# A change to a kernel

A Trainium2 kernel in raw Bass. Each change is traced through the code before it is run; then its result is given, and at the end why.

## The inputs

From the reference program:

~~~python
D_MODEL = 1024
BATCH = 1
SEQ = 2048
DEPTH = 2
N_META = 16
N_MIXERS = 2
N_CONV_LAYERS = (DEPTH + 1) // 2
N_GLA_LAYERS = DEPTH // 2
DN_ALPHA = (2 * DEPTH) ** 0.25
DN_BETA = (8 * DEPTH) ** -0.25
LN_EPS = 1e-5
RMS_EPS = 1e-6
CONV_CH = D_MODEL
CONV_TAPS = 31
CONV_IN = 3 * CONV_CH
GLA_HEADS = 4
GLA_DK = D_MODEL // 2
GLA_DV = D_MODEL
GLA_HK = GLA_DK // GLA_HEADS
GLA_HV = GLA_DV // GLA_HEADS
GLA_GATE_RANK = 16
GLA_TAU = 16.0
GLA_CHUNK = 64
GLA_IN = 2 * GLA_DK + 2 * GLA_DV + GLA_GATE_RANK
DEPTH_2 = 1
D_MIX = D_MODEL
D_ATTN = D_MIX // 2
D_POOL = D_MIX - D_ATTN
HEAD_DIM = 64
N_Q_HEADS = D_ATTN // HEAD_DIM
N_KV_HEADS = 2
Q_PER_KV = N_Q_HEADS // N_KV_HEADS
D_KV = N_KV_HEADS * HEAD_DIM
WINDOW = 128
BLOCK = 128
N_BUCKETS = 32
MAX_DISTANCE = 128
POOL_WINDOWS = (2, 4, 8, 16)
N_POOL_GROUPS = len(POOL_WINDOWS)
POOL_GROUP = D_POOL // N_POOL_GROUPS
D_IN = 2 * D_ATTN + 2 * D_KV + 2 * D_POOL
EPS = 1e-6
NEG = -1e30
_drawn_inputs = setup_inputs
def setup_inputs(seed=0):
    out = dict(first_inputs(seed))
    for name, value in second_inputs(seed + 1).items():
        if name != "x":
            out[name + "_2"] = value
    return out
def setup_inputs(seed=0):
    import zlib
    import numpy as np
    out = dict(_drawn_inputs(seed))
    spreads = {}
    factors = {'conv_b_in': 8.0,
     'conv_b_dw': 8.0,
     'conv_norm_g': 8.0,
     'conv_norm_b': 8.0,
     'conv_b_out': 2.975,
     'gla_b_a': 8.0,
     'gla_norm_g': 8.0,
     'attn_sink_2': 8.0}
    for name, (base, spread) in spreads.items():
        noise = np.random.default_rng([zlib.crc32(name.encode()), seed]).standard_normal(out[name].shape)
        drawn = base * np.exp(spread * noise) if base else spread * noise
        out[name] = __import__('jax').numpy.asarray(drawn.astype(out[name].dtype))
    for name, factor in factors.items():
        out[name] = (out[name] * factor).astype(out[name].dtype)
    return out
~~~

## The kernel

This version passes the check below. Parts that the changes do not touch are left out, as marked.

~~~python
from contextlib import ExitStack
import numpy as np
import concourse.bass as bass
from concourse import mybir
F32 = mybir.dt.float32
F16 = mybir.dt.float16
ACT = mybir.ActivationFunctionType
ALU = mybir.AluOpType
P = 128
D = 1024
KT = D // P
SEQ = 2048
META = 16
L = META + SEQ
DEPTH = 2
ALPHA = (2 * DEPTH) ** 0.25
LN_EPS = 1e-5
# ... lines 18 to 20 left out
WS = 256.0
# ... lines 22 to 26 left out
class Mem:
    def __init__(self, nc, ctx, stage):
        self.nc, self.ctx, self.stage = nc, ctx, stage
# ... lines 30 to 34 left out
    def sb(self, name, shape, dt=F32):
        return self.ctx.enter_context(self.nc.sbuf_tensor(f"{self.stage}_{name}", shape, dt))
    def ps(self, name, shape, dt=F32):
        return self.ctx.enter_context(self.nc.psum_tensor(f"{self.stage}_{name}", shape, dt))
    def sem(self, name):
        self.sems.append(self.nc.alloc_semaphore(name=f"{self.stage}_{name}"))
        return self.sems[-1]
class Ahead:
    def __init__(self, nc):
        self.nc, self.sem, self.count = nc, nc.alloc_semaphore(name="loaded_ahead"), 0
    def load(self, sp, dst, src):
        sp.dma_start(dst, src).then_inc(self.sem, 16)
        self.count += 16
def w_out_room(H):
    return H[:, :, :].rearrange("p k n -> p (k n)").bitcast(F32)[:, 0:KT * D].rearrange("p (k n) -> p k n", k=KT)
def w_out_rows(w_out):
    return w_out.rearrange("(k p) n -> p k n", p=P)
def three_pass(nc, out, w_hi, w_lo, x_hi, x_lo, first, last):
    nc.tensor.matmul(out, w_hi, x_hi, start=first, stop=False)
    nc.tensor.matmul(out, w_hi, x_lo, start=False, stop=False)
    return nc.tensor.matmul(out, w_lo, x_hi, start=False, stop=last)
def conv_mix(nc, ahead, next_w, xT, conv_w, conv_prm, gate_z, H_hi, H_lo, C):
    with ExitStack() as ctx:
        m = Mem(nc, ctx, "cm")
        NW = 3 * P
        xs = C[:, :].rearrange("p (k n) -> p k n", k=KT)
        ws = m.sb("w_stage", [P, KT * NW])
        w_hi = m.sb("w_hi", [P, 2, KT, NW], F16)
        w_lo = m.sb("w_lo", [P, 2, KT, NW], F16)
        prm = m.sb("prm", [P, KT * NPRM])
# ... lines 65 to 68 left out
        ident = m.sb("ident", [P, P])
        glu = m.sb("glu", [P, 2, HALO + L])
        sig = m.sb("sig", [P, 2, TW[0]])
        sz = m.sb("sz", [P, 2, TW[0]])
# ... lines 73 to 77 left out
        s_prm = m.sem("prm_loaded")
        s_wh = m.sem("w_hi_done")
        s_wl = m.sem("w_lo_done")
# ... lines 81 to 83 left out
        s_id, s_diag, s_pt, s_fin = m.sem("ident"), m.sem("diagonals"), m.sem("pe_taps_psum"), m.sem("pe_taps_added")
# ... lines 85 to 94 left out
        def loop(eng, step, last=None):
# ... lines 96 to 124 left out
                def split_w(j, b):
                    act.wait_ge(s_w, 16 * (j + 1))
                    nc.scalar.activation(w_hi[:, b].rearrange("p k n -> p (k n)"), ws[:, :], ACT.Copy,
                                         scale=WS).then_inc(s_wh, 1)
# ... lines 129 to 180 left out
            def _(pool):
                nc.gpsimd.memset(ident[:, :], 0.0).then_inc(s_id, 1)
                pool.wait_ge(s_id, 1)
                nc.gpsimd.affine_select(out=ident[:, :], in_=ident[:, :], compare_op=ALU.not_equal, fill=1.0, base=0,
                                        pattern=[[-1, P]], channel_multiplier=1).then_inc(s_id, 1)
# ... lines 186 to 214 left out
                def split_w(j, b):
                    dve.wait_ge(s_wh, j + 1)
                    nc.vector.scalar_tensor_tensor(out=w_lo[:, b].rearrange("p k n -> p (k n)"), in0=ws[:, :], scalar=WS,
                                                   in1=w_hi[:, b].rearrange("p k n -> p (k n)"), op0=ALU.mult,
                                                   op1=ALU.subtract).then_inc(s_wl, 1)
# ... lines 220 to 264 left out
        self.T, self.u = T, u
# ... lines 266 to 271 left out
        self.first = 0 if self.fixed and self.s == 0 else self.s * P + (META - P)
# ... lines 273 to 278 left out
NS = 1 + SEQ // P
LAST = NS - 1
GROUP = 4 * P
# ... lines 282 to 299 left out
def group_f32(M, k, T, start=None):
    c0, w = group_cols(T)
    start = c0 if start is None else start
    return span(M, start + k * L, w)
def group_split(M, k, T, first=0, n=None, start=None):
    c0, w = group_cols(T)
    start = c0 if start is None else start
    n = w if n is None else n
    M16 = M.bitcast(F16)
    return span(M16, (start + k * L) * 2 + first, n), span(M16, (start + k * L) * 2 + (w + first), n)
def row_cols(H, row, h, first=None):
    first = row.first if first is None else first
# ... lines 312 to 314 left out
def out_layer(nc, ahead, next_loads, stage, rows_in, vecs, rows_out, M, H_hi, H_lo, conv=None, pre_g=None,
              gain=None):
    g_dram, b_dram, bias_dram = vecs
    with ExitStack() as ctx:
        m = Mem(nc, ctx, stage)
        w_hi = m.sb("w_hi", [P, KT, D], F16)
        w_lo = m.sb("w_lo", [P, KT, D], F16)
        w_in = w_out_room(H_hi)
        loaded = ahead.count
        t = m.sb("rows", [P, 4, D])
        g_bc, b_bc = m.sb("g_bc", [P, D]), m.sb("b_bc", [P, D])
        bias_bc = m.sb("bias_bc", [P, D]) if bias_dram is not None else None
        pg_bc = m.sb("pre_g_bc", [P, D]) if pre_g is not None else None
        hn = m.sb("normed", [P, 2, D]) if pre_g is not None else None
        st = m.sb("bn_stats", [P, 2, 12])
        mv = m.sb("mean_var", [P, 2, 2])
        sd = m.sb("std", [P, 2, 3])
        s2 = m.sb("rms", [P, 2, 3])
        ident = m.sb("ident", [P, P])
        eps = m.sb("eps", [P, 3])
        po = [[m.ps(f"out{b}{h}", [P, 512]) for h in range(2)] for b in range(2)]
        pt = [m.ps(f"tr{h}", [P, 512]) for h in range(2)]
        LT = 2 if pre_g is None else 4
        ROUNDS = 2
        s_wh, s_wl = m.sem("w_hi_done"), m.sem("w_lo_done")
        s_vec, s_const, s_bias = m.sem("vectors_loaded"), m.sem("constants_set"), m.sem("bias_scaled")
        s_in = [m.sem(f"rows_loaded{q}") for q in range(4)]
        s_xb = m.sem("bias_added")
        s_mm = m.sem("out_psum")
        s_t = m.sem("residual_sum")
        s_bn = m.sem("bn_stats_done")
        s_mv = m.sem("mean_var_done")
        s_sd = m.sem("std_done")
        s_rs = m.sem("rstd_done")
        s_nm = m.sem("neg_mean_rstd_done")
        s_u = m.sem("normalized")
        s_g = m.sem("times_g")
        s_h = m.sem("h_done")
        s_st = [m.sem(f"h_stored{q}") for q in range(4)]
        s_tr, s_th, s_tl = m.sem("transposed"), m.sem("h_hi_done"), m.sem("h_lo_done")
# ... lines 355 to 366 left out
            prm = m.sb("norm_prm", [P, 2 * KT])
            ones = m.sb("ones_over_d", [P, P])
            rstd = m.sb("rstd", [P, GROUP])
            sl = m.sb("silu", [P, 2, GROUP])
            sz = m.sb("silu_z", [P, 2, GROUP])
            p_mu, p_e2 = m.ps("mean", [P, GROUP]), m.ps("mean_of_squares", [P, GROUP])
            c_sq, c_e2 = m.sem("c_squared"), m.sem("c_sums_added")
            c_msq, c_var, c_sd, c_rs = m.sem("c_mean_sq"), m.sem("c_var"), m.sem("c_std"), m.sem("c_rstd")
            c_d, c_n, c_sl, c_m = m.sem("c_centred"), m.sem("c_normed"), m.sem("c_silu"), m.sem("c_gated")
            c_hi, c_lo = m.sem("c_hi"), m.sem("c_lo")
# ... lines 377 to 394 left out
        with nc.Block() as block:
# ... lines 396 to 404 left out
                def load_gate(T, ks):
                    c0, w = group_cols(T)
                    for k in ks:
                        if not (is_meta(T) and k < 2):
                            sp.wait_ge(c_m, (T + 1) * KT + (k - 1))
                        z = gate_z[k]
                        sp.dma_start(sz[:, k % 2, 0:w], span(z, c0, w)).then_inc(c_sz[k % 2], 16)
# ... lines 412 to 483 left out
                def stats(T):
                    w = group_cols(T)[1]
                    act.wait_ge(c_e2, (T + 1) * KT + KT)
                    if not is_meta(T):
                        act.wait_ge(c_n, (T + 1) * KT)
                    nc.scalar.activation(rstd[:, 0:w], p_mu[:, 0:w], ACT.Square).then_inc(c_msq, 1)
                    act.wait_ge(c_var, T + 2)
                    nc.scalar.activation(rstd[:, 0:w], rstd[:, 0:w], ACT.Sqrt, bias=eps[:, 2:3]).then_inc(c_sd, 1)
# ... lines 492 to 548 left out
            def _(pe):
                def stats(T):
                    w = group_cols(T)[1]
                    for k in range(KT):
                        pe.wait_ge(s_const, NCONST)
                        if k == 0 and not is_meta(T):
                            pe.wait_ge(c_d, (T + 1) * KT)
                        nc.tensor.matmul(p_mu[:, 0:w], ones[:, :], group_f32(M, k, T), start=(k == 0), stop=(k == KT - 1))
                        pe.wait_ge(c_sq, (T + 1) * KT + (k + 1))
                        nc.tensor.matmul(p_e2[:, 0:w], ones[:, :], sl[:, k % 2, 0:w], start=(k == 0),
                                         stop=(k == KT - 1)).then_inc(c_e2, 1)
                def step(row):
                    if row.fixed and row.s == -1:
                        conv_part(stats, lambda T, ks: None, row)
                    if row.ok():
# ... lines 564 to 568 left out
                        for h in range(2):
                            for k in range(KT):
# ... lines 571 to 574 left out
                                mm = three_pass(nc, po[b][h][0:n, :], x_hi, x_lo, w_hi[:, k, cols], w_lo[:, k, cols],
# ... lines 576 to 579 left out
                    if old.ok():
                        n = old.n
                        src = t[0:n, old.r] if pre_g is None else hn[0:n, old.r % 2]
                        pe.wait_ge(s_h if pre_g is None else s_hn, old.s + 1)
                        for h in range(2):
# ... lines 585 to 587 left out
                            for q in range(4):
                                mm = nc.tensor.transpose(pt[h][:, q * P:q * P + n], src[:, (4 * h + q) * P:(4 * h + q + 1) * P],
# ... lines 590 to 593 left out
            def _(dve):
# ... lines 595 to 599 left out
                def stats(T):
                    w = group_cols(T)[1]
                    dve.wait_ge(c_e2, (T + 2) * KT)
                    dve.wait_ge(c_msq, T + 2)
                    nc.vector.tensor_tensor(rstd[:, 0:w], p_e2[:, 0:w], rstd[:, 0:w], ALU.subtract).then_inc(c_var, 1)
                    dve.wait_ge(c_sd, T + 2)
                    nc.vector.reciprocal(rstd[:, 0:w], rstd[:, 0:w]).then_inc(c_rs, 1)
                def tiles(T, ks):
# ... lines 608 to 622 left out
                    for k in ks:
                        n = (T + 1) * KT + k
                        hi, lo = group_split(M, k, T)
# ... lines 626 to 630 left out
                def step(row):
                    if row.ok():
# ... lines 633 to 638 left out
                        for h in range(2):
                            xh = x[:, h * 512:h * 512 + 512]
# ... lines 641 to 646 left out
                    if prev.ok():
                        h_ = t[0:prev.n, prev.r]
                        dve.wait_ge(s_vec, 16 * NVEC)
                        if row.ok():
                            dve.wait_ge(s_bn, 2 * row.s + 2)
                        dve.wait_ge(s_u, prev.s + 1)
                        nc.vector.tensor_tensor(h_, h_, g_bc[0:prev.n, :], ALU.mult).then_inc(s_g, 1)
                    if row.ok():
                        if not prev.ok():
                            dve.wait_ge(s_bn, 2)
                        nc.vector.bn_aggr(mv[0:n, b, :], st[0:n, b, :]).then_inc(s_mv, 1)
                        dve.wait_ge(s_sd, row.s + 1)
                        nc.vector.reciprocal(sd[0:n, b, 1:2], sd[0:n, b, 0:1]).then_inc(s_rs, 1)
                        dve.wait_ge(s_rs, row.s + 1)
                        nc.vector.scalar_tensor_tensor(out=sd[0:n, b, 2:3], in0=mv[0:n, b, 0:1], scalar=-1.0,
                                                       in1=sd[0:n, b, 1:2], op0=ALU.mult, op1=ALU.mult).then_inc(s_nm, 1)
                    if pre_g is not None:
                        o = row.plus(-3)
                        if o.ok():
                            q = o.r % 2
                            dve.wait_ge(s_sd2, o.s + 1)
                            nc.vector.reciprocal(s2[0:o.n, q, 2:3], s2[0:o.n, q, 1:2]).then_inc(s_rs2, 1)
                            dve.wait_ge(s_rs2, o.s + 1)
                            nc.vector.scalar_tensor_tensor(out=hn[0:o.n, q], in0=t[0:o.n, o.r], scalar=s2[0:o.n, q, 2:3],
                                                           in1=pg_bc[0:o.n, :], op0=ALU.mult, op1=ALU.mult).then_inc(s_hn, 1)
                    old = row.plus(-LT)
                    if old.ok():
                        for h in range(2):
                            dve.wait_ge(s_th, 2 * old.s + (h + 1))
                            nc.vector.tensor_tensor(row_cols(H_lo, old, h),
                                                    pt[h][:, :].rearrange("p (k n) -> p k n", k=4)[:, :, 0:old.n],
# ... lines 678 to 683 stand in the diff
TAU = 16.0
BLK = 32
NB = P // BLK
NG = 1 + SEQ // GROUP
NCH = 1 + SEQ // P
NPIECE = 512
QK_PIECES, VR_PIECES = KT * 2 * DK // NPIECE, KT * 2 * DV // NPIECE
PIECES = QK_PIECES + VR_PIECES
VSLOTS = 5
def spread(ap, n):
    return bass.AP(ap.tensor, ap.offset, [list(x) for x in ap.ap] + [[0, n]])
def spread_mid(ap, n):
    d = [list(x) for x in ap.ap]
    return bass.AP(ap.tensor, ap.offset, d[:-1] + [[0, n]] + d[-1:])
def chunks(G):
    return [(0, 0, META)] if G == 0 else [(4 * G - 3 + u, u * P, P) for u in range(4)]
def past(n):
    return None if isinstance(n, int) and n <= 0 else n
def gla_slot(M, i):
    first = (3 + i // 3) * L + i % 3 * NPIECE
    return M[:, first:first + NPIECE]
def gla_first_loads(M, w_heads, w_a):
    src = [w_a[:, h * NPIECE:(h + 1) * NPIECE] for h in range(2)]
    src += [w_heads[0, :, q * NPIECE:(q + 1) * NPIECE] for q in range(PIECES)]
    return [(gla_slot(M, i), x) for i, x in enumerate(src)]
def gla_mix(nc, ahead, next_w, w_heads, w_gate, M, H_hi, H_lo):
    with ExitStack() as ctx:
        m = Mem(nc, ctx, "gm")
        wqk = [m.sb("wqk_hi", [P, KT, 2 * DK], F16), m.sb("wqk_lo", [P, KT, 2 * DK], F16)]
        wvr = [m.sb("wvr_hi", [P, KT, 2 * DV], F16), m.sb("wvr_lo", [P, KT, 2 * DV], F16)]
# ... lines 714 to 732 left out
        og = m.sb("gated", [P, DV])
        ss = m.sb("o_stats", [P, 3])
        mask = m.sb("mask", [P, P])
        ident = m.sb("ident", [P, P])
        cst = m.sb("consts", [P, 3])
        zero, one, eps = cst[:, 0:1], cst[:, 1:2], cst[:, 2:3]
        loaded = ahead.count
# ... lines 740 to 745 left out
        s_wh, s_wl, s_wg = m.sem("w_hi_done"), m.sem("w_lo_done"), m.sem("gate_w_loaded")
# ... lines 747 to 751 left out
        s_lg, s_q, s_k = m.sem("logit_psum"), m.sem("q_psum"), m.sem("k_psum")
        s_x, s_ab, s_e, s_ln = m.sem("logit"), m.sem("abs"), m.sem("exp_abs"), m.sem("log1p")
        s_g, s_bm = m.sem("log_sigmoid"), m.sem("decay_rel")
        s_sc, s_sd = m.sem("scan"), m.sem("block_logs")
# ... lines 756 to 758 left out
        s_vr, s_v, s_re, s_rl, s_rg, s_rs = (m.sem("vr_psum"), m.sem("v_done"), m.sem("r_exp"), m.sem("r_log"),
# ... lines 760 to 782 left out
        def mixed(hd, c, n):
            T, u = (c - 1) // 4, (c - 1) % 4
            c0, w = group_cols(T) if c else (0, META)
# ... lines 786 to 801 left out
        def pairs(s):
            R = [(s - 1,) + c for c in chunks(s - 1)] if s >= 1 else []
            V = [(s,) + c for c in chunks(s)] if s < NG else []
# ... lines 805 to 814 left out
                def load(hd, qs):
                    for q in qs:
                        sp.wait_ge(s_wl, hd * PIECES + (2 if q < WIDE_PIECES + 2 else q + 1))
                        sp.dma_start(wst[:, q % 2, :], cols(hd, q, q + 1)).then_inc(s_w[q % 2], 16)
# ... lines 819 to 1213 left out
HD = 64
QT = D // 2 // P
BAND = 3 * P
NBLK = SEQ // P
HEADS = 2 * QT
PITCH = 4 * P
WCOLS = KT * 2 * P
def band(n):
    first, last = max(n - 1, 0), min(n + 1, NBLK - 1)
# ... lines 1223 to 1231 left out
    first = (QT + i) * L if i < 4 else (QT + i - 2) * L + WCOLS // 2
# ... lines 1233 to 1240 left out
        w = [m.sb("w_hi", [P, 2, KT, P], F16), m.sb("w_lo", [P, 2, KT, P], F16)]
        kT = m.sb("kT", [P, SEQ])
        v = m.sb("v", [P, NBLK, P])
        bias = m.sb("bias", [P, HEADS * BAND])
# ... lines 1245 to 1249 left out
        sg = m.sb("gate", [P, 2, GROUP])
        sb = m.sb("scores", [P, 2, 2, BAND])
# ... lines 1252 to 1254 left out
        og = m.sb("gated", [P, GROUP])
        mx, nm, sm, es, ri = (m.sb(x, [P, 2, 2]) for x in ("max", "neg_max", "sum", "sink_exp", "rsum"))
        ident = m.sb("ident", [P, P])
        one = m.sb("one", [P, 1])
        loaded = ahead.count
# ... lines 1260 to 1265 left out
        s_wh, s_wl = m.sem("w_hi_done"), m.sem("w_lo_done")
        s_in, s_c = m.sem("small_loaded"), m.sem("constants")
        s_bp, s_bs, s_bo, s_bias = m.sem("bias_psum"), m.sem("bias_rows"), m.sem("bias_copied"), m.sem("bias_loaded")
        s_nsk = m.sem("neg_sink")
        s_kp, s_kT, s_vp, s_v = m.sem("k_psum"), m.sem("kT_done"), m.sem("v_psum"), m.sem("v_done")
        s_q, s_g, s_qe = m.sem("q_psum"), m.sem("gate_psum"), m.sem("qT_done")
        s_ge, s_gl, s_gs, s_sg = m.sem("gate_exp"), m.sem("gate_log"), m.sem("gate_sigmoid"), m.sem("gate_silu")
        s_og, s_hi, s_lo = m.sem("gated"), m.sem("mixed_hi"), m.sem("mixed_lo")
        s_s, s_pt, s_pv, s_ot = m.sem("scores_psum"), m.sem("probsT_psum"), m.sem("o_psum"), m.sem("oT_psum")
        s_ad, s_mx, s_nm, s_ed = m.sem("biased"), m.sem("max"), m.sem("neg_max"), m.sem("sink_minus_max")
# ... lines 1276 to 1297 left out
                def load(p):
                    for h in range(2):
                        sp.wait_ge(s_wl, 2 * p + (h + 1))
                        cols = slice(h * (WCOLS // 2), (h + 1) * (WCOLS // 2))
                        src = w_tiles[p, :, cols] if isinstance(p, int) else \
                            w_tiles[bass.ds(p, 1), :, cols].rearrange("a p n -> (a p) n")
                        sp.dma_start(wst[:, h, :], src).then_inc(s_w[h], 16)
# ... lines 1305 to 1312 left out
                def tile(p, last):
                    if not last:
                        load(p + 1)
                loop(sp, tile)
            @block.gpsimd
            def _(pool):
                nc.gpsimd.memset(ident[:, :], 0.0).then_inc(s_c, 1)
                nc.gpsimd.memset(one[:, :], 1.0).then_inc(s_c, 1)
                pool.wait_ge(s_c, 2)
                nc.gpsimd.affine_select(out=ident[:, :], in_=ident[:, :], compare_op=ALU.not_equal, fill=1.0, base=0,
                                        pattern=[[-1, P]], channel_multiplier=1).then_inc(s_c, 1)
# ... lines 1324 to 1353 left out
                def gate(g, par):
                    act.wait_ge(s_g, g + 1)
                    if (x := past(g - 1)) is not None:
                        act.wait_ge(s_og, x)
                    nc.scalar.activation(sg[:, par, :], p_g[:, :], ACT.Exp, scale=-1.0 / WS).then_inc(s_ge, 1)
                    act.wait_ge(s_ge, g + 1)
                    nc.scalar.activation(sg[:, par, :], sg[:, par, :], ACT.Ln, bias=one[:, :]).then_inc(s_gl, 1)
                    act.wait_ge(s_gl, g + 1)
                    nc.scalar.activation(sg[:, par, :], sg[:, par, :], ACT.Exp, scale=-1.0).then_inc(s_gs, 1)
# ... lines 1363 to 1515 left out
                def gate(g, par):
                    dve.wait_ge(s_gs, g + 1)
                    x = sg[:, par, :]
                    nc.vector.scalar_tensor_tensor(out=x, in0=p_g[:, :], scalar=1.0 / WS, in1=x, op0=ALU.mult,
                                                   op1=ALU.mult).then_inc(s_sg, 1)
# ... lines 1521 to 1554 left out
                def gated(p, T):
                    g = p * 4 + T
                    dve.wait_ge(s_ot, 4 * g + 4)
                    dve.wait_ge(s_sg, g + 1)
                    if (x := past(g)) is not None:
                        dve.wait_ge(s_hi, x)
                        dve.wait_ge(s_lo, x)
                    nc.vector.tensor_tensor(og[:, :], p_ot[:, :], sg[:, T % 2, :], ALU.mult).then_inc(s_og, 1)
# ... lines 1563 to 1596 left out
def pool_mix(nc, ahead, next_w, w_pool_in, pool_w, pool_scale, edges, M, H_hi, H_lo):
    G = len(WINDOWS)
    NE = sum(w - 1 for w in WINDOWS)
    NT = SEQ // GROUP
    WIDE = SEQ + 2 * MARGIN
# ... lines 1602 to 1604 left out
        w = [m.sb("w_hi", [P, 2, KT, 2 * P], F16), m.sb("w_lo", [P, 2, KT, 2 * P], F16)]
        ub = m.sb("u", [P, 2, WIDE])
        sa, sc = m.sb("sums_a", [P, WIDE]), m.sb("sums_b", [P, WIDE])
        sg = m.sb("gate", [P, 2, SEQ])
        og = m.sb("gated", [P, GROUP])
        pw = m.sb("pool_w", [P, G, P])
        ps = m.sb("pool_scale", [P, G])
# ... lines 1612 to 1617 left out
        s_wh, s_wl = m.sem("w_hi_done"), m.sem("w_lo_done")
        s_in, s_c, s_ps = m.sem("small_loaded"), m.sem("constants"), m.sem("scale_done")
        s_u, s_ue, s_g = m.sem("u_psum"), m.sem("u_done"), m.sem("gate_psum")
# ... lines 1621 to 1624 left out
        loaded = ahead.count
# ... lines 1626 to 1635 left out
            def _(sp):
                sp.dma_start(pw[:, :, :], pool_w.rearrange("g c d -> c g d")).then_inc(s_in, 16)
                sp.dma_start(ps[:, :], pool_scale).then_inc(s_in, 16)
                sp.dma_start(ed[:, :], bass.AP(edges.tensor, edges.offset, [[0, P], [1, NE]])).then_inc(s_in, 16)
                for g in range(1, G):
                    for h in range(2):
                        if g >= 2:
                            sp.wait_ge(s_wl, 2 * g + h - 1)
                        sp.dma_start(wst[:, h, :], w_pool_in[g, :, h * (WCOLS // 2):(h + 1) * (WCOLS // 2)]).then_inc(s_w[h], 16)
                sp.wait_ge(s_g, NT * G)
                ahead.load(sp, w_out_room(H_hi), w_out_rows(next_w))
            @block.gpsimd
            def _(pool):
                nc.gpsimd.memset(one[:, :], 1.0).then_inc(s_c, 1)
                for side in (0, MARGIN + SEQ):
                    nc.gpsimd.memset(ub[:, :, side:side + MARGIN], 0.0).then_inc(s_c, 1)
# ... lines 1652 to 1782 left out
def final_layer(nc, ahead, post_g, rows_in, rows_out, M, H_hi):
    with ExitStack() as ctx:
        m = Mem(nc, ctx, "fo")
        w_hi, w_lo = m.sb("w_hi", [P, KT, D], F16), m.sb("w_lo", [P, KT, D], F16)
        w_in = w_out_room(H_hi)
        loaded = ahead.count
        t = m.sb("rows", [P, 2, D])
# ... lines 1790 to 1801 left out
        def rows(dram, i, first):
            return dram[first + i * P:first + (i + 1) * P, :] if isinstance(i, int) else dram[bass.ds(first + i * P, P), :]
        with nc.Block() as block:
            @block.sync
            def _(sp):
# ... lines 1807 to 1809 left out
                def tile(i, b, j=0, last=False):
                    sp.wait_ge(s_r, i + 1)
                    sp.dma_start(rows(rows_out, i, 0), t[:, b, :]).then_inc(s_out[b], 16)
                    if not last:
                        sp.wait_ge(s_out[b], 16 * j + 16)
                        sp.dma_start(t[:, b, :], rows(rows_in, i + 2, META)).then_inc(s_in[b], 16)
# ... lines 1816 to 1824 left out
            def _(pool):
                nc.gpsimd.memset(eps[:, :], EPSS).then_inc(s_c, 1)
# ... lines 1827 to 1833 left out
            def _(act):
# ... lines 1835 to 1838 left out
                def tile(i, b, j):
                    act.wait_ge(s_mm, i + 1)
                    if (v := past(i - 1)) is not None:
                        act.wait_ge(s_r, v)
                    for h in range(2):
                        nc.scalar.activation(y[:, b, h * 512:(h + 1) * 512], po[b][h][:, :], ACT.Square,
                                             accum_out=ss[:, b, h:h + 1]).then_inc(s_sq, 1)
                    act.wait_ge(s_su, i + 1)
                    nc.scalar.activation(ss[:, b, 2:3], ss[:, b, 2:3], ACT.Sqrt, scale=1.0 / D, bias=eps[:, :]).then_inc(s_rt, 1)
                body(act, tile)
            @block.tensor
            def _(pe):
                def at(T, u):
# ... lines 1852 to 1854 left out
                    for h in range(2):
                        for k in range(KT):
                            hi, lo = group_split(M, k, T, P * u, P)
# ... lines 1858 to 1860 left out
                            mm = three_pass(nc, po[u % 2][h][:, :], hi, lo, w_hi[:, k, cols], w_lo[:, k, cols], k == 0,
# ... lines 1862 to 1869 left out
            def _(dve):
                for k in range(KT):
                    dve.wait_ge(s_wh, k + 1)
                    nc.vector.scalar_tensor_tensor(out=w_lo[:, k, :], in0=w_in[:, k, :], scalar=WS, in1=w_hi[:, k, :],
                                                   op0=ALU.mult, op1=ALU.subtract).then_inc(s_wl, 1)
                dve.wait_ge(s_v, 16)
                def tile(i, b, j):
                    dve.wait_ge(s_sq, 2 * i + 2)
                    if (v := past(i - 1)) is not None:
                        dve.wait_ge(s_rs, v)
                    nc.vector.tensor_tensor(ss[:, b, 2:3], ss[:, b, 0:1], ss[:, b, 1:2], ALU.add).then_inc(s_su, 1)
                    dve.wait_ge(s_rt, i + 1)
                    nc.vector.reciprocal(ss[:, b, 3:4], ss[:, b, 2:3]).then_inc(s_rs, 1)
                    dve.wait_ge(s_rs, i + 1)
                    for h in range(2):
                        c = slice(h * 512, h * 512 + 512)
                        nc.vector.scalar_tensor_tensor(out=y[:, b, c], in0=po[b][h][:, :], scalar=ss[:, b, 3:4], in1=g_bc[:, c],
                                                       op0=ALU.mult, op1=ALU.mult).then_inc(s_y, 1)
                    dve.wait_ge(s_in[b], 16 * j + 16)
                    dve.wait_ge(s_y, 2 * i + 2)
                    nc.vector.tensor_tensor(t[:, b, :], t[:, b, :], y[:, b, :], ALU.add).then_inc(s_r, 1)
                body(dve, tile)
def program(nc, xT, x_rows, conv_w, conv_prm, norm_prm, conv_w_out, conv_b_out, ln_g, ln_b, gla_w, gla_w_a, gla_w_gate,
            gla_gain, gla_w_out, pre_g, w_kv, w_attn, onehot, rel_bias, sink, w_pool, pool_w, pool_scale, edges, w_out,
            post_g, out):
    gate_z = nc.dram_tensor("gate_z", (KT, P, L), F32, kind="Internal").ap()
    h1 = nc.dram_tensor("h1_rows", (L, D), F32, kind="Internal").ap()
    h2 = nc.dram_tensor("h2_rows", (L, D), F32, kind="Internal").ap()
    copies = nc.dram_tensor("bias_copies", (HEADS, (P + 1) * PITCH), F32, kind="Internal").ap()
    with ExitStack() as ctx:
        H_hi = ctx.enter_context(nc.sbuf_tensor("H_hi", [P, KT, L], F16))
        H_lo = ctx.enter_context(nc.sbuf_tensor("H_lo", [P, KT, L], F16))
# ... lines 1902 to 1909 stand in the diff
        attn_mix(nc, ahead, w_pool[0], w_attn, onehot, rel_bias, sink, copies, M, H_hi, H_lo)
        pool_mix(nc, ahead, w_out, w_pool, pool_w, pool_scale, edges, M, H_hi, H_lo)
        final_layer(nc, ahead, post_g, h2, out, M, H_hi)
def k_major(w):
    return w.reshape(KT, P, -1).transpose(1, 0, 2).reshape(P, -1)
def bucket_onehot():
    rel = np.arange(PITCH) - (2 * P - 1)
    n = np.abs(rel)
    nf = np.maximum(n, 1).astype(np.float32)
    large = 8 + (np.log(nf / np.float32(8)) / np.float32(np.log(16.0)) * np.float32(8)).astype(np.int32)
    bucket = np.where(rel > 0, 16, 0) + np.where(n < 8, n, np.minimum(large, 15))
    bucket = np.where(n <= P, bucket, 32)
    return (np.arange(33)[:, None] == bucket[None]).astype(np.float32)
def layout(i):
# ... lines 1924 to 1927 left out
    norm_prm = np.stack([i["conv_norm_g"][0].reshape(KT, P), i["conv_norm_b"][0].reshape(KT, P)], 1)
    q, k, v, r, a = np.split(i["gla_w_in"][0], [GH * DK, 2 * GH * DK, 2 * GH * DK + D, 2 * GH * DK + 2 * D], 1)
    part = lambda w, j, n: w[:, j * n:(j + 1) * n]
    gla_w = np.stack([np.concatenate([k_major(np.concatenate([part(q, j, DK), part(k, j, DK)], 1)),
# ... lines 1932 to 1945 left out
    return dict(
# ... lines 1947 to 1949 left out
        gla_w=gla_w, gla_w_a=w_a.reshape(P, -1), gla_w_gate=w_gate, gla_gain=i["gla_norm_g"][0].reshape(2, P).T,
# ... lines 1951 to 1969 left out
~~~

## The check

Each version is built for the chip and then run in the instruction-level simulator with its race detector on. The run must end, and the outputs must be finite and agree with the reference within bounds. A version can fail by a data race, a semaphore race, a deadlock, NaN or inf, wrong values, a read of memory that it has not written, or a refusal by the build. The simulator fills memory that was never written with NaN and refuses most reads of bytes that still belong to an earlier tile. The race detector takes semaphore waits and drains, with what follows from them, as order. Queue order serves between TensorE's matmuls and transposes, except in the row-tile case below; on another engine it does not order a compute instruction's write after an earlier compute instruction's read, whatever the distance. It also counts as data races, when nothing orders them, two engines on one PSUM bank and 32-partition quadrant, reads included; two matmuls from different row tiles of one tiling mode into one bank and quadrant; and two Pool instructions in which different Q7 cores both read or both write the same 16 partitions, the cores being counted from each operand's start partition. A wait on an engine's compute instruction covers its earlier compute instructions. Most reads of SBUF or PSUM bytes last written under another tensor's name are refused, padding included.

## Change 1, to the kernel above

~~~diff
--- before.py
+++ after.py
@@ -678,6 +678,357 @@
                                                     row_cols(H_hi, old, h), ALU.subtract).then_inc(s_tl, 1)
                     conv_part(stats, tiles2, row)
                 row_loop(dve, step, LT, ROUNDS)
+def conv_out(nc, ahead, next_loads, rows_in, vecs, rows_out, norm_prm, gate_z, M, H_hi, H_lo):
+    g_dram, b_dram, bias_dram = vecs
+    with ExitStack() as ctx:
+        m = Mem(nc, ctx, "co")
+        R = 3
+        GROUPS = ((0, META + 2 * P), (META + 2 * P, 2 * P)) + tuple((META + g * GROUP, GROUP) for g in range(1, SEQ // GROUP))
+        GROUP_OF = (0,) * 3 + (1,) * 2 + (2,) * 4 + (3,) * 4 + (4,) * 4
+        STATS = {0: 2, 3: 3, 7: 4}
+        NORMS = {0: (1, range(KT)), 1: (2, range(4)), 2: (2, range(4, 8)), 4: (3, range(4)), 5: (3, range(4, 8)),
+                 8: (4, range(4)), 9: (4, range(4, 8))}
+        UNITS = {0: (1, range(KT))}
+        UNITS.update({4 * T + u - 7: (T, range(2 * u, 2 * u + 2)) for T in (2, 3, 4) for u in range(4)})
+        w_hi = m.sb("w_hi", [P, KT, D], F16)
+        w_lo = m.sb("w_lo", [P, KT, D], F16)
+        w_in = w_out_room(H_hi)
+        loaded = ahead.count
+        t = m.sb("rows", [P, 4, D])
+        g_bc, b_bc, bias_bc = m.sb("g_bc", [P, D]), m.sb("b_bc", [P, D]), m.sb("bias_bc", [P, D])
+        st = m.sb("bn_stats", [P, 2, 12])
+        mv = m.sb("mean_var", [P, 2, 2])
+        sd = m.sb("std", [P, 2, 3])
+        eps = m.sb("eps", [P, 2])
+        ident = m.sb("ident", [P, P])
+        ones = m.sb("ones_over_d", [P, P])
+        prm = m.sb("norm_prm", [P, 2 * KT])
+        sq = m.sb("c_squares", [P, 2, GROUP])
+        sl = m.sb("silu", [P, R, GROUP])
+        sz = m.sb("silu_z", [P, R, GROUP])
+        po = [[m.ps(f"out{b}{h}", [P, 512]) for h in range(2)] for b in range(2)]
+        pt = [m.ps(f"tr{h}", [P, 512]) for h in range(2)]
+        p_mu, p_e2 = m.ps("mean", [P, GROUP]), m.ps("mean_of_squares", [P, GROUP])
+        M16 = M.bitcast(F16)
+        s_wh, s_wl = m.sem("w_hi_done"), m.sem("w_lo_done")
+        s_vec, s_bv, s_prm = m.sem("vectors_loaded"), m.sem("bias_loaded"), m.sem("prm_loaded")
+        s_ones, s_id, s_eps, s_bias = m.sem("ones_set"), m.sem("ident_set"), m.sem("eps_set"), m.sem("bias_scaled")
+        s_in = [m.sem(f"rows_loaded{q}") for q in range(4)]
+        s_st = [m.sem(f"h_stored{q}") for q in range(4)]
+        s_xb, s_mm, s_t, s_bn, s_mv = (m.sem("bias_added"), m.sem("out_psum"), m.sem("residual_sum"), m.sem("bn_stats_done"),
+                                       m.sem("mean_var_done"))
+        s_sd, s_rs, s_nm, s_u, s_g, s_h = (m.sem("std_done"), m.sem("rstd_done"), m.sem("neg_mean_rstd_done"), m.sem("normalized"),
+                                           m.sem("times_g"), m.sem("h_done"))
+        s_lg, s_lh = m.sem("last_times_g"), m.sem("last_h_done")
+        s_tr, s_th, s_tl = m.sem("transposed"), m.sem("h_hi_done"), m.sem("h_lo_done")
+        c_sq, c_e2 = m.sem("c_squared"), m.sem("c_sums_added")
+        c_msq, c_var, c_sd, c_rs = m.sem("c_mean_sq"), m.sem("c_var"), m.sem("c_std"), m.sem("c_rstd")
+        c_d, c_n, c_sl, c_m = m.sem("c_centred"), m.sem("c_normed"), m.sem("c_silu"), m.sem("c_gated")
+        c_hi, c_lo = m.sem("c_hi"), m.sem("c_lo")
+        c_sz = [m.sem(f"siluz_loaded{q}") for q in range(R)]
+        def n_of(s):
+            return META if s == 0 else P
+        def first_of(s):
+            return 0 if s == 0 else META + (s - 1) * P
+        def dram_rows(dram, s):
+            return dram[first_of(s):first_of(s) + n_of(s), :]
+        def tile(s):
+            return t[0:n_of(s), s % 4]
+        def c_tile(T, k):
+            return M[:, k * L + GROUPS[T][0]:k * L + sum(GROUPS[T])]
+        def c_half(T, k, lo, first=0, n=None):
+            c0, w = GROUPS[T]
+            first += 2 * (k * L + c0) + lo * w
+            return M16[:, first:first + (w if n is None else n)]
+        def units(eng, s):
+            T, ks = UNITS.get(s, (0, ()))
+            for k in ks:
+                eng(T, k)
+        def wait_h(eng, s):
+            if s == LAST:
+                eng.wait_ge(s_lh, 2)
+            else:
+                eng.wait_ge(s_h, s + 1)
+        with nc.Block() as block:
+            @block.sync
+            def _(sp):
+                def load_row(s):
+                    if s >= 4:
+                        sp.wait_ge(s_st[s % 4], 16 * (s // 4))
+                        sp.wait_ge(s_tr, 2 * (s - 4) + 2)
+                    sp.dma_start(tile(s), dram_rows(rows_in, s)).then_inc(s_in[s % 4], 16)
+                def load_gate(T, k):
+                    n, (c0, w) = T * KT + k, GROUPS[T]
+                    if n >= R:
+                        sp.wait_ge(c_m, n - R + 1)
+                    sp.dma_start(sz[:, n % R, 0:w], gate_z[k][:, c0:c0 + w]).then_inc(c_sz[n % R], 16)
+                def store_row(s):
+                    wait_h(sp, s)
+                    sp.dma_start(dram_rows(rows_out, s), tile(s)).then_inc(s_st[s % 4], 16)
+                def vector(buf, v, sem):
+                    sp.dma_start(buf[:, :], bass.AP(v.tensor, v.offset, [[0, P], [1, D]])).then_inc(sem, 16)
+                sp.dma_start(prm[:, :], norm_prm).then_inc(s_prm, 16)
+                for k in range(R):
+                    load_gate(0, k)
+                vector(bias_bc, bias_dram, s_bv)
+                for s in range(3):
+                    load_row(s)
+                for k in range(R, KT):
+                    load_gate(0, k)
+                vector(g_bc, g_dram, s_vec)
+                vector(b_bc, b_dram, s_vec)
+                for s in range(NS + 1):
+                    units(load_gate, s)
+                    if s >= 2:
+                        store_row(s - 2)
+                    if 3 <= s + 2 < NS and s + 2 < 4:
+                        load_row(s + 2)
+                    if 4 <= s + 1 < NS:
+                        load_row(s + 1)
+                    if s == LAST - 2:
+                        sp.wait_ge(s_mm, 2 * (LAST - 3))
+                        for dst, src in next_loads:
+                            ahead.load(sp, dst, src)
+                store_row(LAST)
+                for q in range(4):
+                    sp.wait_ge(s_st[q], 16 * len(range(q, NS, 4)))
+            @block.gpsimd
+            def _(pool):
+                nc.gpsimd.memset(ones[:, :], 1.0 / D).then_inc(s_ones, 1)
+                nc.gpsimd.memset(ident[:, :], 0.0).then_inc(s_id, 1)
+                pool.wait_ge(s_id, 1)
+                nc.gpsimd.affine_select(out=ident[:, :], in_=ident[:, :], compare_op=ALU.not_equal, fill=1.0, base=0,
+                                        pattern=[[-1, P]], channel_multiplier=1).then_inc(s_id, 1)
+                def add_bias(s):
+                    if s == 0:
+                        pool.wait_ge(s_bias, 1)
+                    pool.wait_ge(s_in[s % 4], 16 * (s // 4) + 16)
+                    nc.gpsimd.tensor_tensor(tile(s), tile(s), bias_bc[0:n_of(s), :], ALU.add).then_inc(s_xb, 1)
+                def gate(T, k):
+                    n, w = T * KT + k, GROUPS[T][1]
+                    pool.wait_ge(c_sl, n + 1)
+                    pool.wait_ge(c_sz[n % R], 16 * (n // R) + 16)
+                    nc.gpsimd.tensor_tensor(sl[:, n % R, 0:w], sl[:, n % R, 0:w], sz[:, n % R, 0:w], ALU.mult).then_inc(c_m, 1)
+                def low(T, k):
+                    n, w = T * KT + k, GROUPS[T][1]
+                    pool.wait_ge(c_hi, n + 1)
+                    nc.gpsimd.tensor_tensor(c_half(T, k, 1), sl[:, n % R, 0:w], c_half(T, k, 0), ALU.subtract).then_inc(c_lo, 1)
+                def gated(T, ks):
+                    for i, k in enumerate(ks):
+                        gate(T, k)
+                        if i:
+                            low(T, ks[i - 1])
+                    if len(ks):
+                        low(T, ks[-1])
+                def scale_shift(s):
+                    if s == 0:
+                        pool.wait_ge(s_vec, 16 * 2)
+                    pool.wait_ge(s_u, s + 1)
+                    nc.gpsimd.tensor_tensor(tile(s), tile(s), g_bc[0:n_of(s), :], ALU.mult).then_inc(s_g, 1)
+                    pool.wait_ge(s_g, s + 1)
+                    nc.gpsimd.tensor_tensor(tile(s), tile(s), b_bc[0:n_of(s), :], ALU.add).then_inc(s_h, 1)
+                gated(0, range(KT))
+                add_bias(0)
+                for s in range(NS):
+                    gated(*UNITS.get(s, (0, ())))
+                    if s >= 1:
+                        scale_shift(s - 1)
+                    if s + 1 < NS:
+                        add_bias(s + 1)
+            @block.scalar
+            def _(act):
+                nc.scalar.preload_act_table_set("sqrt_and_others")
+                act.wait_ge(s_eps, 2)
+                def square(T, k):
+                    if T >= 1 and k == 0:
+                        act.wait_ge(c_var, T)
+                    elif T >= 1 or k >= 2:
+                        act.wait_ge(c_e2, T * KT + k - 1)
+                    nc.scalar.activation(sq[:, k % 2, 0:GROUPS[T][1]], c_tile(T, k), ACT.Square).then_inc(c_sq, 1)
+                def mean_square(T):
+                    w = GROUPS[T][1]
+                    act.wait_ge(c_e2, T * KT + KT)
+                    nc.scalar.activation(sq[:, 0, 0:w], p_mu[:, 0:w], ACT.Square).then_inc(c_msq, 1)
+                    act.wait_ge(c_var, T + 1)
+                    nc.scalar.activation(p_e2[:, 0:w], p_e2[:, 0:w], ACT.Sqrt, bias=eps[:, 1:2]).then_inc(c_sd, 1)
+                def silu(T, k):
+                    n, w = T * KT + k, GROUPS[T][1]
+                    act.wait_ge(c_n, n + 1)
+                    if n == 0:
+                        act.wait_ge(s_prm, 16)
+                    if n >= R:
+                        act.wait_ge(c_lo, n - R + 1)
+                    nc.scalar.activation(sl[:, n % R, 0:w], c_tile(T, k), ACT.Silu, scale=prm[:, 2 * k:2 * k + 1],
+                                         bias=prm[:, 2 * k + 1:2 * k + 2]).then_inc(c_sl, 1)
+                def high(T, k):
+                    n, w = T * KT + k, GROUPS[T][1]
+                    act.wait_ge(c_m, n + 1)
+                    nc.scalar.activation(c_half(T, k, 0), sl[:, n % R, 0:w], ACT.Copy).then_inc(c_hi, 1)
+                def gated(T, ks, beside=None):
+                    for i, k in enumerate(ks):
+                        if i == 0:
+                            silu(T, k)
+                        if i + 1 < len(ks):
+                            silu(T, ks[i + 1])
+                        high(T, k)
+                        if beside:
+                            beside(k)
+                def split_w(h):
+                    for k in range(KT):
+                        c = slice(h * 512, h * 512 + 512)
+                        nc.scalar.activation(w_hi[:, k, c], w_in[:, k, c], ACT.Copy, scale=WS).then_inc(s_wh, 1)
+                def next_squares(k):
+                    for i in ((2 * k - 8, 2 * k - 7) if k >= 4 else ()):
+                        square(1, i)
+                for k in range(KT):
+                    square(0, k)
+                act.wait_ge(ahead.sem, loaded)
+                split_w(0)
+                mean_square(0)
+                act.wait_ge(s_bv, 16)
+                nc.scalar.activation(bias_bc[:, :], bias_bc[:, :], ACT.Copy, scale=1.0 / ALPHA).then_inc(s_bias, 1)
+                gated(0, range(KT), next_squares)
+                split_w(1)
+                mean_square(1)
+                for s in range(NS + 2):
+                    gated(*UNITS.get(s, (0, ())))
+                    if s >= 2:
+                        n, first = n_of(s - 2), first_of(s - 2)
+                        for h in range(2):
+                            act.wait_ge(s_tr, 2 * (s - 2) + h + 1)
+                            nc.scalar.activation(H_hi[:, 4 * h:4 * h + 4, first:first + n],
+                                                 pt[h][:, :].rearrange("p (k n) -> p k n", k=4)[:, :, 0:n], ACT.Copy).then_inc(s_th, 1)
+                    if s < NS:
+                        n, b = n_of(s), s % 2
+                        act.wait_ge(s_mv, s + 1)
+                        nc.scalar.activation(sd[0:n, b, 0:1], mv[0:n, b, 1:2], ACT.Sqrt, bias=eps[0:n, 0:1]).then_inc(s_sd, 1)
+                        act.wait_ge(s_nm, s + 1)
+                        nc.scalar.activation(tile(s), tile(s), ACT.Identity, scale=sd[0:n, b, 1:2],
+                                             bias=sd[0:n, b, 2:3]).then_inc(s_u, 1)
+                    if s in STATS:
+                        for k in range(KT):
+                            square(STATS[s], k)
+                        mean_square(STATS[s])
+            @block.tensor
+            def _(pe):
+                def stats(T):
+                    w = GROUPS[T][1]
+                    if T:
+                        pe.wait_ge(c_n, T * KT)
+                    else:
+                        pe.wait_ge(s_ones, 1)
+                    for k in range(KT):
+                        nc.tensor.matmul(p_mu[:, 0:w], ones[:, :], c_tile(T, k), start=(k == 0), stop=(k == KT - 1))
+                        pe.wait_ge(c_sq, T * KT + k + 1)
+                        nc.tensor.matmul(p_e2[:, 0:w], ones[:, :], sq[:, k % 2, 0:w], start=(k == 0),
+                                         stop=(k == KT - 1)).then_inc(c_e2, 1)
+                def transposes(s):
+                    n = n_of(s)
+                    for h in range(2):
+                        if s == LAST:
+                            pe.wait_ge(s_lh, h + 1)
+                        elif h == 0:
+                            pe.wait_ge(s_h, s + 1)
+                        if s:
+                            pe.wait_ge(s_th, 2 * s + h - 1)
+                            pe.wait_ge(s_tl, 2 * s + h - 1)
+                        for q in range(4):
+                            c = (4 * h + q) * P
+                            mm = nc.tensor.transpose(pt[h][:, q * P:q * P + n], tile(s)[:, c:c + P], ident[0:n, 0:n])
+                        mm.then_inc(s_tr, 1)
+                stats(0)
+                stats(1)
+                for s in range(NS + 2):
+                    if s < NS:
+                        T, n = GROUP_OF[s], n_of(s)
+                        pe.wait_ge(c_lo, (T + 1) * KT)
+                        for h in range(2):
+                            if s >= 2:
+                                pe.wait_ge(s_t, 2 * (s - 2) + h + 1)
+                            for k in range(KT):
+                                if s == 0:
+                                    pe.wait_ge(s_wl, h * KT + k + 1)
+                                at = first_of(s) - GROUPS[T][0]
+                                c = slice(h * 512, h * 512 + 512)
+                                mm = three_pass(nc, po[s % 2][h][0:n, :], c_half(T, k, 0, at, n), c_half(T, k, 1, at, n),
+                                                w_hi[:, k, c], w_lo[:, k, c], k == 0, k == KT - 1)
+                            mm.then_inc(s_mm, 1)
+                    if s == 2:
+                        pe.wait_ge(s_id, 2)
+                    if s >= 2:
+                        transposes(s - 2)
+                    if s in STATS:
+                        stats(STATS[s])
+            @block.vector
+            def _(dve):
+                def split_w(h):
+                    for k in range(KT):
+                        c = slice(h * 512, h * 512 + 512)
+                        dve.wait_ge(s_wh, h * KT + k + 1)
+                        nc.vector.scalar_tensor_tensor(out=w_lo[:, k, c], in0=w_in[:, k, c], scalar=WS, in1=w_hi[:, k, c],
+                                                       op0=ALU.mult, op1=ALU.subtract).then_inc(s_wl, 1)
+                def finish(T):
+                    w = GROUPS[T][1]
+                    dve.wait_ge(c_msq, T + 1)
+                    nc.vector.tensor_tensor(p_e2[:, 0:w], p_e2[:, 0:w], sq[:, 0, 0:w], ALU.subtract).then_inc(c_var, 1)
+                    dve.wait_ge(c_sd, T + 1)
+                    nc.vector.reciprocal(p_e2[:, 0:w], p_e2[:, 0:w]).then_inc(c_rs, 1)
+                def normed(T, ks):
+                    w = GROUPS[T][1]
+                    def scaled(k):
+                        dve.wait_ge(c_d, T * KT + k + 1)
+                        nc.vector.tensor_tensor(c_tile(T, k), c_tile(T, k), p_e2[:, 0:w], ALU.mult).then_inc(c_n, 1)
+                    dve.wait_ge(c_rs, T + 1)
+                    for i, k in enumerate(ks):
+                        nc.vector.tensor_tensor(c_tile(T, k), c_tile(T, k), p_mu[:, 0:w], ALU.subtract).then_inc(c_d, 1)
+                        if i:
+                            scaled(ks[i - 1])
+                    scaled(ks[-1])
+                for i, e in enumerate((LN_EPS / ALPHA ** 2, LN_EPS)):
+                    nc.vector.memset(eps[:, i:i + 1], e).then_inc(s_eps, 1)
+                split_w(0)
+                finish(0)
+                normed(0, range(KT))
+                split_w(1)
+                finish(1)
+                for s in range(NS + 2):
+                    if s in NORMS:
+                        normed(*NORMS[s])
+                    if s < NS:
+                        n, b, x = n_of(s), s % 2, tile(s)
+                        dve.wait_ge(s_xb, s + 1)
+                        for h in range(2):
+                            xh = x[:, h * 512:h * 512 + 512]
+                            dve.wait_ge(s_mm, 2 * s + h + 1)
+                            nc.vector.scalar_tensor_tensor(out=xh, in0=po[b][h][0:n, :], scalar=1.0 / (WS * ALPHA), in1=xh,
+                                                           op0=ALU.mult, op1=ALU.add).then_inc(s_t, 1)
+                        for h in range(2):
+                            dve.wait_ge(s_t, 2 * s + h + 1)
+                            nc.vector.bn_stats(st[0:n, b, 6 * h:6 * h + 6], x[:, h * 512:h * 512 + 512]).then_inc(s_bn, 1)
+                        dve.wait_ge(s_bn, 2 * s + 2)
+                        nc.vector.bn_aggr(mv[0:n, b, :], st[0:n, b, :]).then_inc(s_mv, 1)
+                        dve.wait_ge(s_sd, s + 1)
+                        nc.vector.reciprocal(sd[0:n, b, 1:2], sd[0:n, b, 0:1]).then_inc(s_rs, 1)
+                        dve.wait_ge(s_rs, s + 1)
+                        nc.vector.tensor_scalar(sd[0:n, b, 2:3], mv[0:n, b, 0:1], sd[0:n, b, 1:2], -1.0, ALU.mult,
+                                                ALU.mult).then_inc(s_nm, 1)
+                    if s == LAST:
+                        for h in range(2):
+                            c = slice(h * 512, h * 512 + 512)
+                            dve.wait_ge(s_vec, 16 * 2)
+                            dve.wait_ge(s_u, NS)
+                            nc.vector.tensor_tensor(tile(LAST)[:, c], tile(LAST)[:, c], g_bc[:, c], ALU.mult).then_inc(s_lg, 1)
+                            dve.wait_ge(s_lg, h + 1)
+                            nc.vector.tensor_tensor(tile(LAST)[:, c], tile(LAST)[:, c], b_bc[:, c], ALU.add).then_inc(s_lh, 1)
+                    if s >= 2:
+                        n, first = n_of(s - 2), first_of(s - 2)
+                        for h in range(2):
+                            dve.wait_ge(s_th, 2 * (s - 2) + h + 1)
+                            nc.vector.tensor_tensor(H_lo[:, 4 * h:4 * h + 4, first:first + n],
+                                                    pt[h][:, :].rearrange("p (k n) -> p k n", k=4)[:, :, 0:n],
+                                                    H_hi[:, 4 * h:4 * h + 4, first:first + n], ALU.subtract).then_inc(s_tl, 1)
+                    if s in STATS:
+                        finish(STATS[s])
 GH = 4
 DK = D // 2 // GH
 DV = D // GH
@@ -1902,8 +2253,8 @@
         M = ctx.enter_context(nc.sbuf_tensor("mixed", [P, KT * L], F32))
         ahead = Ahead(nc)
         conv_mix(nc, ahead, conv_w_out, xT, conv_w, conv_prm, gate_z, H_hi, H_lo, M)
-        out_layer(nc, ahead, gla_first_loads(M, gla_w, gla_w_a), "co", x_rows, (ln_g[0:1], ln_b[0:1], conv_b_out), h1, M,
-                  H_hi, H_lo, conv=(norm_prm, gate_z))
+        conv_out(nc, ahead, gla_first_loads(M, gla_w, gla_w_a), x_rows, (ln_g[0:1], ln_b[0:1], conv_b_out), h1, norm_prm,
+                 gate_z, M, H_hi, H_lo)
         gla_mix(nc, ahead, gla_w_out, gla_w, gla_w_gate, M, H_hi, H_lo)
         out_layer(nc, ahead, attn_first_loads(M, w_kv, w_attn), "go", h1, (ln_g[1:2], ln_b[1:2], None), h2, M, H_hi, H_lo,
                   pre_g=pre_g, gain=gla_gain)
~~~

### Trace

**1. Hunks in order.**
- Hunk 1 adds `conv_out`, stage "co". It allocates new SBUF buffers (`sq`, `sl` and `sz` with R=3, `t` with 4 slots). It uses eight PSUM tensors: `po` ×4, `pt` ×2, `p_mu`, `p_e2`. It brings its own semaphores, five column groups in `M`, and the schedules `STATS`, `NORMS`, `UNITS`.
- Some work now sits on Pool: bias add, gating, low halves, scale and shift.
- Hunk 2 replaces the `out_layer(..., "co", ..., conv=...)` call by `conv_out`. The "go" call stays.

**2. Shapes and tables.** `GROUPS` is (0,272), (272,256), (528,512), (1040,512), (1552,512), ending at 2064 = L. `GROUP_OF` has 3+2+4+4+4 = 17 entries = NS. Row 3 starts at 272, row 5 at 528, row 9 at 1040, row 13 at 1552, so the offsets agree. `UNITS` keys are 0, 1–4 (T=2), 5–8 (T=3), 9–12 (T=4).

**3. Does it fit?** In bytes per partition:
- `H_hi`+`H_lo` 66048 and `M` 66048: 132096.
- `w_hi`+`w_lo` 32768: 164864. `t` 16384: 181248.
- Three vectors 12288: 193536.
- `sq` 4096, `sl` 6144, `sz` 6144: 209920.
- `ident`, `ones` 1024: 210944.
- `prm` 64, `st` 96, `mv` 16, `sd` 24, `eps` 8: 211152.

The Trainium skill puts usable trn2 SBUF at about 208 KiB. About 1,700 bytes remain, enough for rounding the small tiles. PSUM is eight 2 KiB tensors, exactly eight banks.

**4. Start-up: can the engines block each other?** DVE sets `eps` first, which releases ACT's `s_eps` 2. ACT runs `square(0,k)`; k=2 waits `c_e2` 1, the matmul of slot 0. After `split_w(0)`, `mean_square(0)` waits `c_e2` 8 and `c_var` 1. DVE gives `c_var` after its own `split_w(0)`, which needs only `s_wh` 8. ACT's `gated(0)` issues silu0, silu1, high0, silu2, high1, silu3. Pool issues gate0, gate1, low0, gate2, low1. silu3 waits `c_lo` 1 (low0), which needs high0, already issued. `next_squares` from k=4 needs PE `stats(1)`, waiting `c_n` 8; DVE finishes `normed(0)` before it blocks in `split_w(1)`. No cycle.

**5. Is `sq[:,0]` overwritten while read?** `mean_square` writes it after all eight E2 matmuls. `finish(T)` reads it and increments `c_var`. `square(T,0)` waits `c_var >= T`, so finish T-1 has read it. `square(T,1)` waits `c_e2 >= 8T`, covering the old k=7 matmul. Closed.

**6. PSUM of the statistics.** `p_mu` passes from PE to ACT (`c_e2`), then DVE (through `c_msq`, `c_rs`). `p_e2` passes DVE, ACT (`c_var`), DVE (`c_sd`). PE returns only after `pe.wait_ge(c_n, T * KT)`, which follows the last multiply of group T-1. No two engines share a bank with nothing to order them. Each DVE instruction takes one PSUM tensor input (`p_e2` with `sq`, `c_tile` with `p_mu` or `p_e2`). PSUM writes are fp32.

**7. In-place halves in `M`.** `high` puts fp16 over the first half of `c_tile(T,k)`. It waits `c_m` n+1, and Pool's gate had waited `c_sl` n+1, so silu has read the tile. `low` writes the second half after `c_hi`. PE waits `c_lo >= 8(T+1)` before using the group. `sl` slot n%3 is rewritten after `c_lo` n-2, covering low n-3 and, through `c_hi`, high n-3. The `sz` reload waits `c_m` n-2, and that gate had consumed the prior `c_sz` count.

**8. Rows, first trips.** s=0: DVE normalises group 1, ACT and Pool gate it, PE runs row 0 with `s_wl` up to 16, then `stats(2)` after `c_n` 16. `finish(2)` gives the `c_rs` 3 that `NORMS[1]` needs. s=2: ACT waits `s_tr` for row 0; PE waits `s_h` 1, given by Pool's `scale_shift(0)` at s=1. Row 2 reuses `po[0]` after `s_t` 1 and 2.

**9. Middle trips.** `stats(3)` at s=3 needs `c_n` 24, which `NORMS[2]` reaches. `stats(4)` at s=7 needs 32, from `NORMS[5]`. Row 5 needs `c_lo` 24 (units 1–4), row 9 needs 32 (units 5–8), row 13 needs 40 (units 9–12). Each is supplied a trip earlier. SP at s loads row s+1 after row s-3 was stored and transposed at s-1; Pool's `add_bias(s+1)` then has its row.

**10. Same-engine reuse of `mv`, `sd`, `st`.** Does `bn_aggr(s)` overwrite `mv` still read by `tensor_scalar(s-2)`? DVE's row starts with `dve.wait_ge(s_xb, s + 1)`. Pool issued that add after `scale_shift(s-2)`, which waited `s_u` s-1, which ACT gave after `s_nm` s-1. The read is ordered, and so are ACT's reads of `sd`. `st` is freed by the earlier `s_sd` wait, which follows `s_mv`.

**11. Does `H_hi` destroy the staged weights?** `w_in` lives in `H_hi`. ACT's first `H_hi` write waits `s_tr` 1; PE had waited `s_wl` 16 in row 0, so both split engines are done.

**12. Loads ahead into `M`.** `gla_first_loads` has 2+12 = 14 slots in segments 3–7, columns 0–1535. SP waits `s_mm` 26 at s=14: rows 0–12, all of groups 0–3 (columns to 1551). Group 4 begins at 1552 and is untouched.

**13. Transposes.** PE rewrites `pt[h]` after `s_th` and `s_tl` 2s+h-1, the previous row's half h. DVE reads `pt` only after ACT (`s_th`). Row 0 fills 16 columns per slot and only those are read. `ident` is covered by `s_id` 2.

**14. Last row.** Pool gives `s_h` for rows 0–15. DVE handles row 16 by halves after `s_u` 17, with `s_lg` between multiply and add. PE at s=18 and SP use `s_lh`. Final `s_st` waits are 80, 64, 64, 64, matching 5, 4, 4, 4 stores.

**15. Values.** Residual: x + bias/α + po/(WS·α), the target divided by α, with epsilon LN_EPS/α² in `eps[:,0]`. Normalisation is then exact. Convolution norm uses `eps[:,1]`. `bias_bc` is scaled before Pool reads it (`s_bias`).

**16. Legality.** Pool touches no PSUM and all its operands start at partition 0, so core numbering matches. The left-out lines do not show whether `preload_act_table_set` appears elsewhere; nothing printed contradicts it.

**17. Weighing.** No fault was found. The riskiest new access is the DVE/ACT reuse of `mv` and `sd`, closed indirectly by `dve.wait_ge(s_xb, s + 1)`; next is the early load into `M`, closed by `sp.wait_ge(s_mm, 2 * (LAST - 3))`. The forecast is that the version passes, with SBUF space the residual doubt.

Verdict before the run: it passes the check (chance of passing: 83 in 100).

### Result

The version passed the check. It also gave the right result on a Trainium2 chip.

## Why change 1 passed

A near version deadlocked:

~~~text
DeadlockException: Deadlock detected!
simulate(): machine quiescent with 57 timeline(s) still parked — deadlock:
  core 0 I-3064: parked on SemWait { wait: SyncWait { sync_type: semaphore, id: 142, ant_name: Some("co_c_gated"), wait_mode: sem_ge_imm, wait_value: Some(1), wait_reg: None }, receive_overhead_ns: 0 }
  core 0 I-3241: parked on SemWait { wait: SyncWait { sync_type: semaphore, id: 141, ant_name: Some("co_c_silu"), wait_mode: sem_ge_imm, wait_value: Some(1), wait_reg: None }, receive_overhead_ns: 8 }
[cut]
~~~

From that version to this one:

~~~diff
--- before.py
+++ after.py
@@ -712,5 +712,5 @@
         M16 = M.bitcast(F16)
         s_wh, s_wl = m.sem("w_hi_done"), m.sem("w_lo_done")
-        s_vec, s_bv = m.sem("vectors_loaded"), m.sem("bias_loaded")
+        s_vec, s_bv, s_prm = m.sem("vectors_loaded"), m.sem("bias_loaded"), m.sem("prm_loaded")
         s_ones, s_id, s_eps, s_bias = m.sem("ones_set"), m.sem("ident_set"), m.sem("eps_set"), m.sem("bias_scaled")
         s_in = [m.sem(f"rows_loaded{q}") for q in range(4)]
@@ -768,5 +768,5 @@
                 def vector(buf, v, sem):
                     sp.dma_start(buf[:, :], bass.AP(v.tensor, v.offset, [[0, P], [1, D]])).then_inc(sem, 16)
-                sp.dma_start(prm[:, :], norm_prm).then_inc(s_vec, 16)
+                sp.dma_start(prm[:, :], norm_prm).then_inc(s_prm, 16)
                 for k in range(R):
                     load_gate(0, k)
@@ -823,5 +823,5 @@
                 def scale_shift(s):
                     if s == 0:
-                        pool.wait_ge(s_vec, 16 * 3)
+                        pool.wait_ge(s_vec, 16 * 2)
                     pool.wait_ge(s_u, s + 1)
                     nc.gpsimd.tensor_tensor(tile(s), tile(s), g_bc[0:n_of(s), :], ALU.mult).then_inc(s_g, 1)
@@ -856,5 +856,5 @@
                     act.wait_ge(c_n, n + 1)
                     if n == 0:
-                        act.wait_ge(s_vec, 16 * 3)
+                        act.wait_ge(s_prm, 16)
                     if n >= R:
                         act.wait_ge(c_lo, n - R + 1)
@@ -1016,4 +1016,5 @@
                         for h in range(2):
                             c = slice(h * 512, h * 512 + 512)
+                            dve.wait_ge(s_vec, 16 * 2)
                             dve.wait_ge(s_u, NS)
                             nc.vector.tensor_tensor(tile(LAST)[:, c], tile(LAST)[:, c], g_bc[:, c], ALU.mult).then_inc(s_lg, 1)
~~~

SP issues in program order, and its fourth gate load, `load_gate(0, 3)`, must wait `c_m` 1, the first product of the Pool engine. That wait stands before `vector(g_bc, g_dram, s_vec)`. Pool's first `gate` waits `c_sl` 1, so the first `silu` must not depend on anything SP issues after that load. The line `act.wait_ge(s_prm, 16)` keeps this: `prm` is SP's first transfer and has its own semaphore.

In the near version `prm`, `g_bc` and `b_bc` shared `s_vec`, and the first `silu` waited `act.wait_ge(s_vec, 16 * 3)`. Only 16 could arrive, because both vector loads sat behind SP's `c_m` wait. The cycle ran SP, ACT, Pool, SP. The message fits: `co_c_gated` 1 at I-3064 is likely SP's `load_gate(0, 3)`, since ACT's `high` for slot 0 is behind the stuck `silu`; `co_c_silu` 1 at I-3241 is likely Pool's `gate(0, 0)`. The ACT wait is not in the printed part.

With `prm` counted apart, `s_vec` totals 32, so `pool.wait_ge(s_vec, 16 * 2)` can be met. The rule comes from the code: a wait must not need an increment issued behind it. The added DVE wait repeats an order that already comes through `s_xb`.

The trace in hindsight. Step 4 came nearest, but its start-up walk covers ACT, Pool, PE and DVE and leaves out SP: it tests neither the `c_m` 1 wait before `load_gate(0, 3)` nor which semaphore releases the first `silu`. "No cycle" is true of the passing version, yet the edge that broke the near version was not examined, and step 17 names `mv`, `sd` and the early load as the riskiest places instead. The recount agrees: 211152 bytes with about 1,700 left, 14 slots, `s_mm` 26, final store waits 80, 64, 64, 64. The pass settles the space doubt and the left-out-lines doubt of step 16 about `preload_act_table_set`.

To carry over. When a new stage puts several one-time loads on one queue among loads that wait on a consumer's progress, check that the consumer's first wait counts only loads issued ahead of the first such wait.
